# A change to a kernel

A Trainium2 kernel in Tile. Each change is traced through the code before it is run; then its result is given, and at the end why.

## The inputs

From the reference program:

~~~python
D_MODEL = 1024
BATCH = 1
SEQ = 256
DEPTH = 2
CONV_WIDTH = D_MODEL
CONV_TAPS = 3
RWKV_HEAD_DIM = 64
RWKV_WIDTH = D_MODEL
RWKV_HEADS = RWKV_WIDTH // RWKV_HEAD_DIM
RWKV_DECAY_LORA = max(32, int(round(1.8 * D_MODEL ** 0.5 / 32)) * 32)
RWKV_AAA_LORA = max(32, int(round(1.8 * D_MODEL ** 0.5 / 32)) * 32)
RWKV_MV_LORA = max(32, int(round(1.3 * D_MODEL ** 0.5 / 32)) * 32)
RWKV_GATE_LORA = max(32, int(round(0.6 * D_MODEL ** 0.8 / 32)) * 32)
RWKV_GN_EPS = 1e-5 * RWKV_HEAD_DIM
RWKV_COLS = 3 * RWKV_WIDTH + RWKV_DECAY_LORA + RWKV_AAA_LORA + RWKV_GATE_LORA
DILATED_GROUPS = ((128, 1), (512, 4), (2048, 16))
N_DIL_GROUPS = len(DILATED_GROUPS)
ATTN_HEADS_PER_GROUP = 8
ATTN_HEAD_DIM = 64
ATTN_WIDTH = N_DIL_GROUPS * ATTN_HEADS_PER_GROUP * ATTN_HEAD_DIM
ATTN_OUT_WIDTH = ATTN_HEADS_PER_GROUP * ATTN_HEAD_DIM
ATTN_BLOCK = 128
ROT_DIM = ATTN_HEAD_DIM // 4
ROPE_THETA = 500000.0
N_EXPERTS = 16
N_EXPERT_GROUPS = 4
TOP_K = 2
LN_EPS = 1e-5
~~~

The reference program's inputs, by name, type and shape:

~~~text
x: float32 [1, 256, 1024]
positions: int32 [1, 256]
ln_in_g: float32 [1024]
ln_in_b: float32 [1024]
w_in: float32 [2, 1024, 14112]
conv_w: float32 [2, 3, 1024]
rwkv_mu: float32 [2, 3360]
rwkv_w0: float32 [2, 1024]
rwkv_w2: float32 [2, 64, 1024]
rwkv_a0: float32 [2, 1024]
rwkv_a2: float32 [2, 64, 1024]
rwkv_g2: float32 [2, 160, 1024]
rwkv_v0: float32 [1, 1024]
rwkv_v1: float32 [1, 1024, 32]
rwkv_v2: float32 [1, 32, 1024]
rwkv_k_k: float32 [2, 1024]
rwkv_k_a: float32 [2, 1024]
rwkv_r_k: float32 [2, 16, 64]
rwkv_lnx_g: float32 [2, 1024]
rwkv_lnx_b: float32 [2, 1024]
p_a: float32 [2, 1024, 1024]
p_b: float32 [2, 1024, 1024]
p_c: float32 [2, 512, 1024]
w_o: float32 [2, 1024, 1024]
ln1_g: float32 [2, 1024]
ln1_b: float32 [2, 1024]
w_router: float32 [1024, 16]
router_bias: float32 [16]
w_gate: float32 [2, 16, 1024, 512]
w_up: float32 [2, 16, 1024, 512]
w_down: float32 [2, 16, 512, 1024]
ln2_g: float32 [2, 1024]
ln2_b: float32 [2, 1024]
~~~

## The kernel

This version passes the check below. Parts that the changes do not touch are left out, as marked.

~~~python
import math
import numpy as np
import concourse.bass as bass
import concourse.tile as tile
from concourse import mybir
F32 = mybir.dt.float32
F32R = mybir.dt.float32r
I32 = mybir.dt.int32
AF = mybir.ActivationFunctionType
ALU = mybir.AluOpType
AX = mybir.AxisListType
PSUM = bass.MemoryType.PSUM
D = 1024
S = 256
DEPTH = 2
KC = D // 128
NE = 16
CAP = 64
ALPHA = (2 * DEPTH) ** 0.25
LN_EPS = 1e-5
GN_EPS = 1e-5 * 64
C_DECAY = math.exp(-0.5)
GROUPS = ((128, 1), (512, 4), (2048, 16))
NEG = -1e30
FAR = 10000.0
O_GATE, O_CONV, O_RWKV, O_ATTN = 0, 3072, 6144, 9504
def _cm(v):
    return np.ascontiguousarray(v.reshape(-1, 128).T)
# ... lines 29 to 69 left out
_PCOLS = [("mu_r", 8), ("mu_k", 8), ("mu_v", 8), ("mu_l", 3), ("k_a", 8), ("w0", 8), ("a0", 8), ("v0", 8), ("k_k", 8),
          ("r_k", 8), ("lnx_g", 8), ("lnx_b", 8), ("conv", 24), ("lx_g", 8), ("lx_b", 8), ("l1_g", 8), ("l1_b", 8)]
_POFF = {}
# ... lines 73 to 76 left out
NPC = _n
NDV = _POFF["k_k"]
NPAR = 2 * NPC + KC * NE + NE
STAGES = [[(name, j) for stages in o for name, js in [stages.split()] for j in map(int, js)] for o in (
# ... lines 81 to 84 left out
    def wave(j):
        return [("w_in", O_RWKV + i * 1024 + 256 * j, 0) for i in range(3)]
    def attn(hh):
        return [("w_in", O_ATTN + i * 1536 + g * 512 + hh * 256, int(i == 2)) for g in range(3) for i in range(3)]
    def under(name, j):
        i = 0 if name == "p_a" else 2
        return [("w_in", O_GATE + i * 1024 + 256 * j, 0), (name, 256 * j, 1 if name == "p_c" else 0)]
# ... lines 92 to 103 left out
def _layout(inp):
# ... lines 105 to 128 left out
    arr["cst"], arr["cstm"] = _constants()[1]
    def tiles(w, c, rows):
        k = w.shape[0] // 128
        t = w[:, c:c + 256].reshape(k, 128, 256).transpose(1, 0, 2)
        if rows:
            return [t[:, o:o + 4].reshape(128, 1024) for o in range(0, k, 4)]
        return [t[:, :, o:o + 128].reshape(128, 1024) for o in (0, 128)]
# ... lines 136 to 141 left out
        src = {n: f[n][l] for n in ("p_a", "p_b", "p_c", "w_o")}
# ... lines 143 to 176 left out
N4, N2, NG, NP, NZ, NSM, NSS, AHEAD, AHEAD_E, SPLIT, NM, NT = 31, 19, 6, 2, 1, 12, 2, 5, 41, 2, 15, 16
AH = 4
LAG = ((0, 3, 1, 0, 1, 5, 0, 0, 0, 0, 1, 0), (1, 3, 0, 0, 0, 5, 1, 0, 2, 3, 1, 2))
class Net:
    def __init__(self, tc, ap, out, dbg=None):
        self.tc, self.nc, self.ap, self.out, self.dbg = tc, tc.nc, ap, out, dbg
        self.n = 0
    def _t(self, tag, bufs, shape, dt, name, pool=None):
        self.n += 1
        return (pool or self.sb).tile(list(shape), dt, tag=tag, bufs=bufs, name=f"{name}_{self.n}")
    def pair(self, shape, name, dt=F32):
        return [self.t4(shape, name, dt) for _ in range(2)]
    def t4(self, shape, name, dt=F32):
        return self._t("t4", N4, shape, dt, name)
    def t2(self, shape, name, dt=F32):
        return self._t("t2", N2, shape, dt, name, self.wk)
    def tg(self, shape, name, dt=F32):
        return self._t("tg", NG, shape, dt, name)
    def tp(self, shape, name):
        return self._t("tp", NP, shape, F32, name, self.wk)
    def tz(self, shape, name):
        return self._t("tz", NZ, shape, F32, name, self.wk)
    def sm(self, shape, name, dt=F32):
        return self._t("sm", NSM, shape, dt, name)
    def bank(self, name):
        self.n += 1
        return self.ps.tile([128, 512], F32, tag="b", bufs=8, name=f"{name}_{self.n}")
    def show(self, name, ap):
        if self.dbg is not None and name in self.dbg:
            for i in range(2):
                self.nc.sync.dma_start(self.dbg[name][:, i, :], ap[i])
    def c(self, name):
        i, o, w = self.coff[name]
        if i:
            return self.cstm[:, o:o + w]
        return self.cst[:, o - 128:o - 128 + w] if o else self.ident
    def pcol(self, t, l, name, j=0, w=1):
        o = l * (NDV if t is self.dv else NPC) + _POFF[name] + j
        return t[:, o:o + w]
    def rsqrt(self, v, name, tag="sm"):
        nc = self.nc
        n = v.shape[1]
        y = self._t(tag, 4 if tag == "nr" else NSM, [128, n], F32, name + "y")
        t = self.sm([128, n], name + "t")
        nc.vector.tensor_scalar(y.bitcast(I32), v.bitcast(I32), -0.5, 1597463007.0, op0=ALU.mult, op1=ALU.add)
# ... lines 222 to 229 left out
    def norm_params(self, i):
        g = self.t4([128, D], "ng")
        b = self.t4([128, D], "nb")
        n = self.ap["norms"]
        self.nc.sync.dma_start(g, n[2 * i:2 * i + 1, :].to_broadcast([128, D]))
        self.nc.sync.dma_start(b, n[2 * i + 1:2 * i + 2, :].to_broadcast([128, D]))
        return g, b
    def norm_scale(self, st, early=None):
# ... lines 238 to 242 left out
        nc.vector.tensor_scalar(v, mv[:, :, 1], LN_EPS, None, op0=ALU.add)
        if early is not None:
            early(mv)
        r = self.rsqrt(v, "ln", "nr")
        nm = self._t("nr", 4, [128, 2], F32, "nm")
        nc.vector.scalar_tensor_tensor(nm, mv[:, :, 0], -1.0, r, op0=ALU.mult, op1=ALU.mult)
        return r, nm, mv
    def to_cm(self, src):
        for pr in range(KC // 2):
            ps = self.bank("tr")
            for cc in range(2):
                for i in range(2):
                    self.nc.tensor.transpose(ps[:, cc * 256 + i * 128:cc * 256 + i * 128 + 128],
                                             src[i][:, (2 * pr + cc) * 128:(2 * pr + cc) * 128 + 128], self.c("ident"))
            yield pr, ps.rearrange("p (c t) -> p c t", c=2)
    def hilo(self, hi, lo, src, eng=None):
        r = self.nc.scalar.copy(hi, src)
        (eng or self.nc.vector).tensor_tensor(lo, src, hi.bitcast(F32), op=ALU.subtract)
        return r
    def warm(self, t, n=1):
        w = min(t.shape[1], 256)
        for _ in range(n):
            self.tc.keep_in_program_order(self.nc.tensor.matmul(self.wb[:, 0:256].rearrange("p (a b) -> p a b", b=w), self.c("ident"),
                                                                t[:, 0:w].unsqueeze(1).to_broadcast([128, 256 // w, w]), start=True, stop=True))
    def load(self, i):
        s, _, parts = self.plan[i]
        if self.mo is not None and not parts and len(self.inmo) < NM and (self.ahead < AHEAD_E or len(self.inmo) * NT <= self.int4 * NM):
            t = self._t("mo", NM, [128, s.shape[1]], F32, "mo", self.mo)
            self.inmo.add(i)
        else:
            t = self.t4([128, s.shape[1]], "raw")
            self.int4 += 1
        self.nc.sync.dma_start(t, s)
        self.loaded[i] = t
    def load_ahead(self, i, n):
        for j in range(i, min(n + self.ahead, len(self.plan))):
            if j not in self.loaded and (j < n + AHEAD or not self.plan[j][2]):
                self.load(j)
    def raw(self, i):
        self.load_ahead(i, i + 1)
        if self.mo is not None and self.ahead == AHEAD:
            j = next(j for j in range(i, len(self.plan)) if not self.plan[j][2])
            while j in self.loaded:
                j += 1
            if len(self.inmo) < NM:
                self.load(j)
        t = self.loaded[i].rearrange("p (k n) -> p k n", k=self.plan[i][1])
        self.loaded[i] = None
        if i in self.inmo:
            self.inmo.remove(i)
        else:
            self.int4 -= 1
        return t
    def next_raw(self):
        self.asked += 1
        return self.raw(self.asked - 1)
    def open_pool(self, name):
        p = self.tc.tile_pool(name=name, bufs=1)
        return p, p.__enter__()
    def split_ahead(self, eng=None, n=SPLIT + 1):
        r = []
        i = self.asked
        while i < len(self.plan) and not self.plan[i][2]:
            i += 1
        while len(self.pre) < n and i + len(self.pre) < len(self.plan) and self.plan[i + len(self.pre)][2]:
            w = self.raw(i + len(self.pre))
            hi = self.t4(w.shape, "wh", F32R)
            lo = self.t4(w.shape, "wl", F32R)
            r.append(self.hilo(hi, lo, w, eng))
            self.pre.append((hi, lo))
        return r
    def next_parts(self):
        self.split_ahead()
        self.asked += 1
        return self.pre.pop(0)
    def mm3(self, out, lh, ll, rh, rl, first, last):
        nc = self.nc
        nc.tensor.matmul(out, lh, rh, start=first, stop=False)
        nc.tensor.matmul(out, lh, rl, start=False, stop=False)
        nc.tensor.matmul(out, ll, rh, start=False, stop=last)
    def dense_w(self, x, tiles=((0, 128), (0, 128))):
        xh, xl = x
        ps = self.bank("dw")
        for c in range(2):
            if len(tiles[c]) == 0:
                continue
            o, m = tiles[c]
            if o == 0:
                wh, wl = self.next_parts()
            k = wh.shape[1]
            for kk in range(k):
                self.mm3(ps[:m, c * 256:c * 256 + 256], wh[:, kk, o:o + m], wl[:, kk, o:o + m],
                         xh[kk // 4][:, kk % 4, :], xl[kk // 4][:, kk % 4, :], kk == 0, kk == k - 1)
                if kk % 4 == 3:
                    self.pump()
        return ps
    def dense_t(self, x):
        xh, xl = x
        ps = [self.bank("dt") for _ in range(2)]
        for hf in range(2):
            wh, wl = self.next_parts()
            for i in range(2):
                t = slice(128 * i, 128 * i + 128)
                for kk in range(4):
                    self.mm3(ps[i][:, 0:256], xh[hf][:, kk, t], xl[hf][:, kk, t], wh[:, kk, :], wl[:, kk, :],
                             hf + kk == 0, hf + kk == 4)
                self.pump()
        return ps
    def pump(self):
        for g in list(self.chains):
            try:
                next(g)
            except StopIteration:
                self.chains.remove(g)
    def drain_attention(self):
        while any(g.__name__ == "attention" for g in self.chains):
            self.pump()
    def drain(self):
        while self.chains:
            self.pump()
    def shift(self, ps, l, mu, j, dst, m=128, nch=2):
        nc = self.nc
        for c in range(nch):
            z = ps[:m, c * 256:c * 256 + 256]
            d = dst[:m, c, :]
            nc.scalar.activation(d, z, AF.Identity, scale=self.pcol(self.dv, l, mu, j + c)[:m])
            nc.vector.scalar_tensor_tensor(d[:, 1:], z[:, 0:255], self.pcol(self.par, l, mu, j + c)[:m], d[:, 1:],
                                           op0=ALU.mult, op1=ALU.add)
    def sig(self, t):
        self.nc.vector.tensor_scalar(t, t, 0.5, 0.5, op0=ALU.mult, op1=ALU.add)
    def wave(self, l, w, r, k, v, lo, low, vf, yb):
# ... lines 374 to 377 left out
        xh, xl, xg, xs, xv = low
# ... lines 379 to 390 left out
        for _ in range(LAG[l][0]):
# ... lines 392 to 414 left out
        P = self.tp([128, 8, 65], "P")
        nc.gpsimd.memset(P[:, :, 0:1], 1.0)
        nc.scalar.activation(P[:, :, 1:65], cum, AF.Exp, scale=-C_DECAY)
        nc.scalar.activation(cum, cum, AF.Exp, scale=C_DECAY)
# ... lines 419 to 443 left out
        kk = self.t2([128, 2, 256], "kk")
# ... lines 445 to 462 left out
        def ch(t):
            return t.rearrange("p j (c2 par t) -> p (j c2) par t", par=2, t=64)
# ... lines 465 to 475 left out
        PC = self.sm([128, 2, 4, 2], "PC")
# ... lines 477 to 495 left out
        UV = [self.t2([128, 2, 2, 2, 64], f"UV{p}") for p in range(2)]
# ... lines 497 to 502 left out
        for _ in range(LAG[l][1]):
            yield
        Z = self.tz([128, 2, 2, 4, 128], "Z")
# ... lines 506 to 522 left out
        XE = self.t2([128, 2, 8, 32], "XE")
        X, E = XE[:, 0], XE[:, 1]
        Zx = Z.rearrange("p q j (c2 par) t -> p (q j c2) (par t)", par=2)
        def strict(u, a, b):
            o = (1 - u) * 128 + u * 64
            return Zx[64 * u + a:64 * u + a + 32, :, o + b:o + b + 32]
        TF = self.t2([128, 8, 64], "TF")
        nv = n2.rearrange("p q j c -> p (q j c)")
        def scaled(d, u, a, b):
            h = slice(64 * u + a, 64 * u + a + 32)
            nc.vector.tensor_tensor(d[h], strict(u, a, b), nv[h].unsqueeze(2).to_broadcast([32, 8, 32]), op=ALU.mult)
# ... lines 534 to 544 left out
        for _ in range(LAG[l][2]):
            yield
        TT = self.t2([128, 2, 8, 32], "TT")
        T, Tt = TT[:, 0], TT[:, 1]
        WW = self.t2([128, 2, 8, 32], "W")
        lev = self.c("lev")
        def bc(a):
            return a.unsqueeze(1).to_broadcast([128, 8, 32])
        def flat(a):
            return a.rearrange("p i t -> p (i t)")
        def below(lv):
            nc.vector.tensor_tensor(E, X, bc(lev[:, 32 * lv:32 * lv + 32]), op=ALU.mult)
        def prod(lhs, rhs, name):
            b = self.bank(name)
            for i in range(8):
                for h in range(4):
                    hs = slice(32 * h, 32 * h + 32)
                    nc.tensor.matmul(b[hs, i * 32:i * 32 + 32], lhs[hs, i, :], rhs[hs, i, :], start=True, stop=True, tile_position=(32 * h, 32 * h))
            return b[:, 0:256].rearrange("p (i t) -> p i t", t=32)
# ... lines 564 to 571 left out
        for lv in range(1, 5):
            W = WW[:, lv % 2]
# ... lines 574 to 593 left out
        W = WW[:, 1]
# ... lines 595 to 611 left out
        for _ in range(LAG[l][3]):
# ... lines 613 to 616 left out
        for c in range(4):
# ... lines 618 to 628 left out
            G = self.t2([128, 2, 64], "G")
# ... lines 630 to 665 left out
        for _ in range(LAG[l][4]):
            yield
        y8 = y.rearrange("p a b c t -> p (a b c) t")
        sm = self.sm([128, 8], "gs")
        nc.vector.tensor_reduce(sm, y8, axis=AX.X, op=ALU.add)
        nc.vector.tensor_scalar(sm, sm, -1.0 / 64, None, op0=ALU.mult)
        nc.vector.tensor_tensor(y8, y8, sm.unsqueeze(2).to_broadcast([128, 8, 64]), op=ALU.add)
# ... lines 673 to 679 left out
        nc.vector.tensor_tensor(y8, y8, rs.unsqueeze(2).to_broadcast([128, 8, 64]), op=ALU.mult)
        for _ in range(LAG[l][5]):
# ... lines 682 to 694 left out
    def router_tables(self):
        nc = self.nc
        self.gw, self.gsum = [], []
        for l in range(DEPTH):
            gw = self.const.tile([128, KC, NE], F32, name=f"gw{l}")
# ... lines 700 to 708 left out
            gsum = self.const.tile([128, 2, NE], F32, name=f"gsum{l}")
# ... lines 710 to 712 left out
    def rope_tables(self):
# ... lines 714 to 728 left out
        self.sin = self.const.tile([128, S], F32, name="sin")
        self.cos = self.const.tile([128, S], F32, name="cos")
        nc.scalar.activation(self.sin, a, AF.Sin)
        nc.scalar.activation(m, a, AF.Sin, scale=0.5)
        nc.vector.tensor_tensor(m, m, m, op=ALU.mult)
        nc.vector.tensor_scalar(self.cos, m, -2.0, 1.0, op0=ALU.mult, op1=ALU.add)
    def attention(self, l, hh, g, q, k, v, st, yc):
        nc = self.nc
        for _ in range(LAG[l][6]):
            yield
        T = []
# ... lines 740 to 750 left out
        for _ in range(LAG[l][7]):
# ... lines 752 to 755 left out
        mx = self.sm([128, 2, 2, 2], "mx")
# ... lines 757 to 774 left out
        for _ in range(LAG[l][8]):
            yield
        nm = self.sm([128, 8], "nmx")
# ... lines 778 to 793 left out
        for _ in range(LAG[l][9]):
# ... lines 795 to 808 left out
        for _ in range(LAG[l][10]):
# ... lines 810 to 828 left out
        def bc(a):
            return a.unsqueeze(2).to_broadcast([128, 8, 64])
        if g == 0:
            acc = self.t2([128, 8, 64], "acc")
            nc.vector.tensor_copy(acc, ov)
            st.append((acc, den, nm))
        else:
            dn = self.sm([128, 8], "dn")
            nc.vector.tensor_tensor(dn, den0, al, op=ALU.mult)
            nc.vector.tensor_tensor(den, dn, den, op=ALU.add)
            nc.vector.tensor_tensor(acc, acc, bc(al), op=ALU.mult)
            nc.vector.tensor_tensor(acc, acc, ov, op=ALU.add)
            st.append((acc, den, nm))
        yield
        if g == 2:
# ... lines 844 to 857 left out
            bv = b.rearrange("p (c t) -> p c t", c=2)
            self.hilo(hi[0][:, 2 * hh:2 * hh + 2, :], lo[0][:, 2 * hh:2 * hh + 2, :], bv)
            yield
    def mixer(self, l, h, vf):
        nc = self.nc
        self.ahead = AHEAD
        wk, self.wk = self.open_pool(f"wk{l}")
        self.cstm = self._t("tm", 1, self.ap["cstm"].shape, F32, "cstm", self.wk)
        src, (r, nm, mv) = h
        self.wb = self.bank("warm")
        self.warm(self.ident, 0)
        self.warm(mv.rearrange("p i n -> p (i n)"), 0 if l else 4)
        self.warm(nm, 0 if l else 4)
        h = self.pair([128, D], "h")
        for hf in range(2):
            o = slice(512 * hf, 512 * hf + 512)
            nc.scalar.activation(h[0][:, o], src[0][hf], AF.Identity, bias=nm[:, 0:1], scale=r[:, 0:1])
            nc.vector.tensor_scalar(h[1][:, o], src[1][hf], r[:, 1:2], nm[:, 1:2], op0=ALU.mult, op1=ALU.add)
        first = self.split_ahead(nc.gpsimd) if l == 0 else None
        x = (self.pair([128, 4, S], "xh", F32R), self.pair([128, 4, S], "xl", F32R))
        import contextlib
        with self.tc.issue_after(first[0].ins) if l == 0 else contextlib.nullcontext():
            for pr, ps in self.to_cm(h):
                o = slice(2 * pr % 4, 2 * pr % 4 + 2)
                t = self.t2([128, 2, 256], "xc")
                for c in range(2):
                    g, b = self.pcol(self.par, l, "lx_g", 2 * pr + c), self.pcol(self.par, l, "lx_b", 2 * pr + c)
                    if c:
                        nc.vector.tensor_scalar(t[:, c, :], ps[:, c, :], g, b, op0=ALU.mult, op1=ALU.add)
                    else:
                        nc.scalar.activation(t[:, c, :], ps[:, c, :], AF.Identity, bias=b, scale=g)
                self.hilo(x[0][pr // 2][:, o, :], x[1][pr // 2][:, o, :], t)
        self.warm(nm, 0 if l else 4)
        lA = self.t2([128, 2, 256], "lA")
        ps = self.dense_w(x, ((0, 128), (0, 128)))
        pt = self.dense_w(x, ((0, 64 if l else 32), ()))
        xh = self.t2([128, 2, 256], "xrh", F32R)
        xg = self.t2([128, 2, 256], "xg", F32R)
        xs = self.t2([128, 2, 256], "xs", F32R)
        xl, xs = xs[:, 0, :], xs[:, 1, :]
        xv = self._t("tv", 1, [128, 256], F32R, "xv", self.wk) if l else None
        def lows():
            for i in range(2):
                self.shift(ps[:, i * 256:i * 256 + 256], l, "mu_l", i, lA[:, i:i + 1, :], 128, 1)
            xt = self.t2([128, 2, 256], "xt")
            nc.gpsimd.memset(xt, 0.0)
            self.shift(pt, l, "mu_l", 2, xt[:, 0:1, :], 32, 1)
            yield
            xr = self.t2([128, 2, 256], "xr")
            nc.scalar.activation(xr[0:64, 0, :], lA[0:64, 0, :], AF.Tanh)
            nc.scalar.activation(lA[:, 1, :], lA[:, 1, :], AF.Tanh, scale=0.5)
            nc.scalar.activation(xt[0:32, 0, :], xt[0:32, 0, :], AF.Tanh, scale=0.5)
            nc.vector.tensor_copy(xr[0:64, 1, :], lA[64:128, 0, :])
            nc.vector.tensor_copy(xr[64:128, 1, :], lA[64:128, 0, :])
# ... lines 912 to 918 left out
            nc.scalar.copy(xh, xr)
            nc.scalar.copy(xg[:, 0, :], lA[:, 1, :])
            for i in (32, 64):
                nc.vector.tensor_copy(xt[i:i + 32], xt[0:32])
            yield
            for i in range(2):
                o = slice(64 * i, 64 * i + 64)
                nc.vector.tensor_tensor(xl[o], xr[o, i], xh[o, i].bitcast(F32), op=ALU.subtract)
            nc.vector.tensor_tensor(xg[:, 1, :], lA[:, 1, :], xg[:, 0, :].bitcast(F32), op=ALU.subtract)
            for i, t in enumerate((xs, xv)[:l + 1]):
                nc.scalar.copy(t, xt[:, i, :])
            yield
            for i, t in enumerate((xs, xv)[:l + 1]):
                nc.vector.tensor_tensor(t[64:96], xt[64:96, i, :], t[64:96].bitcast(F32), op=ALU.subtract)
        self.chains.append(lows())
        low = xh, xl, xg, xs, xv
        self.tc.keep_in_program_order(nc.sync.dma_start(self.cstm, self.ap["cstm"]))
        yb = self.pair([128, 4, S], "yb")
        def wave(w):
            lo = self.t4([128, 4, 256], "lo")
# ... lines 939 to 969 left out
        def two(ps):
            return ps.rearrange("p (c t) -> p c t", c=2)
        def gate():
            ps = self.dense_w(x)
            t = self.tg([128, 2, 256], "gate")
            nc.scalar.activation(t, two(ps), AF.Tanh, scale=0.5)
            return t
        def under(t, ps, m):
            nc.vector.scalar_tensor_tensor(t, t, 1.0, two(ps), op0=ALU.add, op1=ALU.mult)
            if m is not None:
                nc.vector.tensor_tensor(t, m, t, op=ALU.add)
            return t
# ... lines 982 to 1003 left out
        for n, (what, j) in enumerate(STAGES[l]):
# ... lines 1005 to 1015 left out
            elif what == "attn":
                if not yc:
                    yc = ([self.t4([128, 4, 256], "ych", F32R)], [self.t4([128, 4, 256], "ycl", F32R)])
                attn(j, yc)
            else:
                if what == "p_c":
                    self.drain_attention()
                t = gate()
                m[j] = under(t, self.dense_w(ya) if what == "p_a" else self.dense_w(yc, ((0, 128), (128, 128))), m[j])
        gb = [gate() for _ in range(4)]
        self.drain()
        ybs = (self.pair([128, 4, S], "ybh", F32R), self.pair([128, 4, S], "ybl", F32R))
        for i in range(2):
            self.hilo(ybs[0][i], ybs[1][i], yb[i])
        wk.__exit__(None, None, None)
        mo, self.mo = self.open_pool(f"mo{l}")
        self.mo_pool = mo
        mm = (self.pair([128, 4, S], "mh", F32R), self.pair([128, 4, S], "ml", F32R))
        h = self.pair([128, D], "h")
        for i in range(2):
            nc.sync.dma_start(h[i], self.hsave[l, i])
        g, b = self.norm_params(2 * l)
        for j in range(4):
            o = slice(2 * j % 4, 2 * j % 4 + 2)
            mh, ml = mm[0][j // 2][:, o, :], mm[1][j // 2][:, o, :]
            t = under(gb[j], self.dense_w(ybs), m[j])
            nc.scalar.activation(mh, t, AF.Copy, scale=0.5)
            nc.vector.scalar_tensor_tensor(ml, t, 0.5, mh.bitcast(F32), op0=ALU.mult, op1=ALU.subtract)
            if j < 2:
# ... lines 1045 to 1049 left out
        def block(j, ps):
# ... lines 1051 to 1056 left out
            for cc in range(2):
                for i in range(2):
                    nc.tensor.transpose(b[:, cc * 256 + i * 128:cc * 256 + i * 128 + 128],
                                        h[i][:, (2 * j + cc) * 128:(2 * j + cc) * 128 + 128], self.c("ident"))
            hc = self.tg([128, 2, 256], "hc")
            nc.scalar.copy(hc.rearrange("p a b -> p (a b)"), b)
            self.last_hc = hc.rearrange("p a b -> p (a b)")
# ... lines 1064 to 1070 left out
        self.drain()
        self.wb = self.bank("warm")
        self.warm(self.last_hc, 4)
        lg = self.sm([128, 2, NE], "lg")
        def centred(mv):
            for i in range(2):
                nc.vector.scalar_tensor_tensor(lg[:, i, :], gsum[:, 0, :], mv[:, i, 0:1], lb[i][:, 0:NE], op0=ALU.mult, op1=ALU.subtract)
        r, nm, _ = self.norm_scale(st, centred)
        for i in range(2):
            nc.vector.scalar_tensor_tensor(lg[:, i, :], lg[:, i, :], r[:, i:i + 1], gsum[:, 1, :], op0=ALU.mult, op1=ALU.subtract)
        return h, r, nm, lg
    def moe(self, l, u, r, nm, lg):
        nc = self.nc
        self.ahead = AHEAD_E
        nc.scalar.activation(u[0], u[0], AF.Identity, bias=nm[:, 0:1], scale=r[:, 0:1])
        nc.gpsimd.tensor_scalar(u[1], u[1], r[:, 1:2], nm[:, 1:2], op0=ALU.mult, op1=ALU.add)
        self.load_ahead(self.asked, self.asked)
        def s16(n):
            return self.sm([128, 2, NE], n)
        def s2(n):
            return self.sm([128, 2], n)
        def b16(a):
            return a.unsqueeze(2).to_broadcast([128, 2, NE])
        V = nc.vector
        self.warm(lg.rearrange("p i e -> p (i e)"), 1)
        mx = s2("mx")
        V.tensor_reduce(mx, lg, axis=AX.X, op=ALU.min)
        sm = s2("sm")
        ex = s16("ex")
        for i in range(2):
            nc.scalar.activation(ex[:, i, :], lg[:, i, :], AF.Exp, bias=mx[:, i:i + 1], scale=-1.0, accum_out=sm[:, i:i + 1])
        sel = s16("sel")
        for i in range(2):
            V.scalar_tensor_tensor(sel[:, i, :], self.rbias, sm[:, i:i + 1], ex[:, i, :], op0=ALU.mult, op1=ALU.add)
        def before(a, n, name):
            d = self._t("sq", 2, [128, n, 4, 4], F32, name)
            V.tensor_tensor(d, a.unsqueeze(2).to_broadcast([128, n, 4, 4]), a.unsqueeze(3).to_broadcast([128, n, 4, 4]), op=ALU.subtract)
            d16 = d.rearrange("p n a b -> p n (a b)")
            V.tensor_tensor(d16, d16, self.c("before").unsqueeze(1).to_broadcast([128, n, 16]), op=ALU.is_gt)
            c = self.sm([128, n, 4], name)
            V.tensor_reduce(c, d, axis=AX.X, op=ALU.add)
            return c
        self.warm(sel.rearrange("p i e -> p (i e)"), 1)
        sv = sel.rearrange("p i (g e) -> p (i g) e", e=4)
        ce = before(sv, 8, "ce")
        self.warm(ce.rearrange("p i e -> p (i e)"), 1)
        t = self.sm([128, 8, 4], "two")
        V.scalar_tensor_tensor(t, ce, 1.5, sv, op0=ALU.is_lt, op1=ALU.mult)
        self.warm(t.rearrange("p i e -> p (i e)"), 1)
        gs = self.sm([128, 2, 4], "gs")
        V.tensor_reduce(gs.rearrange("p i g -> p (i g)"), t, axis=AX.X, op=ALU.add)
        cg = before(gs, 2, "cg").rearrange("p i g -> p (i g)").unsqueeze(2).to_broadcast([128, 8, 4])
        mask = s16("mask")
        mv = mask.rearrange("p i (g e) -> p (i g) e", e=4)
        V.scalar_tensor_tensor(mv, cg, 4.0, ce, op0=ALU.mult, op1=ALU.add)
        V.tensor_scalar(mv, mv, 1.5, None, op0=ALU.is_lt)
        rb = self.bank("rk")
        m32 = mask.rearrange("p i e -> p (i e)")
        nc.tensor.matmul(rb[:, 0:2 * NE], self.c("tri"), m32, start=True, stop=False)
        nc.tensor.matmul(rb[:, NE:2 * NE], self.c("ones"), mask[:, 0, :], start=False, stop=True)
        rr = s16("rr")
        V.scalar_tensor_tensor(rr, mask, -FAR, rb[:, 0:2 * NE].rearrange("p (i e) -> p i e", i=2), op0=ALU.mult, op1=ALU.add)
        io = self.c("place").unsqueeze(1).to_broadcast([128, 4, 64])
        def places(g):
            o = self.tg([128, 2, 4, 64], "O", F32R)
            e = slice(4 * g, 4 * g + 4)
            for i in range(2):
                V.tensor_tensor(o[:, i], io, rr[:, i, e].unsqueeze(2).to_broadcast([128, 4, 64]), op=ALU.is_equal)
            return o
        self.warm(rr.rearrange("p i e -> p (i e)"), 0)
        nxt = places(0)
        comb = s16("comb")
        V.tensor_tensor(comb, ex, mask, op=ALU.mult)
        V.tensor_reduce(sm, comb, axis=AX.X, op=ALU.add)
        V.reciprocal(sm, sm)
        V.tensor_scalar(sm, sm, 0.5, None, op0=ALU.mult)
        V.tensor_tensor(comb, comb, b16(sm), op=ALU.mult)
        cb = self.bank("cn")
        nc.tensor.matmul(cb[:, 0:2 * NE], self.c("ones"), m32, start=True, stop=True)
        ct = self.sm([128, NE], "ct")
        V.tensor_copy(ct, cb[:, 0:NE])
        V.tensor_tensor(ct, ct, cb[:, NE:2 * NE], op=ALU.add)
        cnt = self.sm([128, 1], "cnt")
        V.tensor_reduce(cnt, ct, axis=AX.X, op=ALU.max)
        cnti = self.sm([128, 1], "cnti", I32)
        V.tensor_copy(cnti, cnt)
        pick = self.pick
        for i in range(2):
            wh, wl = (pick[:, (1 - i) * (128 + 2 * NE) + NE * j:(1 - i) * (128 + 2 * NE) + NE * j + NE] for j in range(2))
            self.hilo(wh, wl, comb[:, i, :])
        over = s16("over")
        V.scalar_tensor_tensor(over, rr, CAP - FAR, comb, op0=ALU.is_ge, op1=ALU.mult)
        acc = [[self.bank("acc") for _ in range(2)] for _ in range(2)]
        def gather(O, xg, k):
            b = self.bank("g")
            for kk in range(2):
                parts = [(t[i], i) for t in (us or (u,)) for i in range(2)]
                for n, (t, i) in enumerate(parts):
                    o = O[:, i].rearrange("p e t -> p (e t)")
                    nc.tensor.matmul(b[:, kk * 256:kk * 256 + 256], t[:, (k + kk) * 128:(k + kk) * 128 + 128],
                                     o if us else o.bitcast(F32), start=(n == 0), stop=(n == len(parts) - 1))
            for kk in range(2):
                d = xg[k // 4][:, (k + kk) % 4, :, :].rearrange("p a t -> p (a t)")
                sc, bi = self.pcol(self.par, l, "l1_g", k + kk), self.pcol(self.par, l, "l1_b", k + kk)
                if kk:
                    V.tensor_scalar(d, b[:, 256:512], sc, bi, op0=ALU.mult, op1=ALU.add)
                else:
                    nc.scalar.activation(d, b[:, 0:256], AF.Identity, bias=bi, scale=sc)
        def rows(O, p, pp, ot, cs):
            n = 2 * NE
            b = self.bank("ot")
            for i in range(2):
                o = O[:, i, 2 * pp:2 * pp + 2, :].rearrange("p e t -> p (e t)")
                nc.tensor.matmul(b[:, 128 * i:128 * i + 128 + n], o, pick[:, n * (1 - i):n * (1 - i) + 128 + n], start=(i == 0), stop=(i == 1), skip_group_check=True)
            V.tensor_copy(ot[:, pp, :].rearrange("p (a t) -> p a t", a=2), b[:, 0:256 + 2 * n].rearrange("p (a t) -> p a t", a=2)[:, :, 0:128])
            for e in range(2):
                h = slice(64 * e, 64 * e + 64)
                w = b[h, 128:128 + n].rearrange("p (a e) -> p e a", a=2)[:, 2 * p + 2 * pp + e, :]
                V.tensor_reduce(cs[h, pp:pp + 1], w, axis=AX.X, op=ALU.add)
        def back(p, hf, ot, yy):
            for i in range(2):
                for y in yy:
                    nc.tensor.matmul(acc[i][hf], ot[:, p % 2, i * 128:i * 128 + 128], y, start=(p == 0 and y is yy[0]),
                                     stop=(p == NE // 2 - 1 and y is yy[1]))
        st = self.sm([128, 2, 2, 6], "st")
        def stats(hf):
            for i in range(2):
                V.bn_stats(st[:, i, hf, :], acc[i][hf])
        us = None
        xg = self.pair([128, 4, 2, 128], "xg")
        for k in range(0, AH, 2):
            gather(nxt, xg, k)
        late = None
        def alpha(hf):
            for part in us:
                for i in range(2):
                    nc.tensor.matmul(acc[i][hf], pick[:, 2 * NE:2 * NE + 128], part[i][:, hf * 512:hf * 512 + 512], start=False, stop=False)
        for p in range(NE // 2):
            if p == NE // 2 - 1:
                most = nc.values_load(cnti[0:1, 0:1], min_val=0, max_val=S)
                for i in range(2):
                    nc.scalar.activation(us[0][i], u[i], AF.Copy, scale=ALPHA)
                    V.scalar_tensor_tensor(us[1][i], u[i], ALPHA, us[0][i].bitcast(F32), op0=ALU.mult, op1=ALU.subtract)
            gu = [self.bank("gu") for _ in range(2)]
            for what in range(2):
                b = gu[what]
                for k in range(KC):
                    if k % 2 == 0:
                        raw = [self.next_raw() for _ in range(2)]
                        if p == 0 and what == 0 and k + AH < KC:
                            gather(nxt, xg, k + AH)
                        elif p == 0 and what == 0 and us is None:
                            us = (self.pair([128, D], "uh", F32R), self.pair([128, D], "ul", F32R))
                            for i in range(2):
                                self.hilo(us[0][i], us[1][i], u[i])
                    if what and k == 4 and p % 2 == 0:
                        rows(nxt, p, 1, ot, cs)
                        if p + 2 < NE // 2:
                            nxt, xn = places(p // 2 + 1), self.pair([128, 4, 2, 128], "xg")
                    for e in range(2):
                        nc.tensor.matmul(b[64 * e:64 * e + 64, :], xg[k // 4][:, k % 4, p % 2, 64 * e:64 * e + 64], raw[e][:, k % 2, :],
                                         start=(k == 0), stop=(k == KC - 1))
                if what == 0:
                    if late is not None:
                        back(*late)
                    if p % 2 == 0:
                        ot, cs = self.tg([128, 2, 256], "OT", F32R), self.sm([128, 2], "cs")
                        rows(nxt, p, 0, ot, cs)
            if p == NE // 2 - 2:
                for i in range(2):
                    for n, op in zip(gb, (ALU.mult, ALU.add)):
                        nc.gpsimd.tensor_tensor(u[i], u[i], n, op=op)
            t = self.tg([128, 512], "th")
            nc.scalar.activation(t, gu[0], AF.Tanh, scale=0.5)
            V.scalar_tensor_tensor(t, t, 1.0, gu[0], op0=ALU.add, op1=ALU.mult)
            V.tensor_tensor(t, t, gu[1], op=ALU.mult)
            more = p + 2 - p % 2 < NE // 2
            if more:
                gather(nxt, xn, p % 2 * 4)
            elif p == NE // 2 - 1:
                alpha(0)
            b = self.bank("ht")
            for k in range(4):
                nc.tensor.transpose(b[:, k * 128:k * 128 + 128], t[:, k * 128:k * 128 + 128], self.c("ident"))
            ht = self.tg([128, 4, 128], "hT")
            nc.scalar.copy(ht.rearrange("p a b -> p (a b)"), b)
            if more:
                gather(nxt, xn, p % 2 * 4 + 2)
            if p == NE // 2 - 1:
                alpha(1)
            if p == NE // 2 - 3:
                gb = self.norm_params(1 + 2 * l)
            yy = []
            for hf in range(2):
                b = self.bank("db")
                for k in range(4):
                    if k % 2 == 0:
                        raw = [self.next_raw() for _ in range(2)]
                    if p == NE // 2 - 1 and hf and k == 2:
                        back(p, 0, ot, yy[0])
                        stats(0)
                        self.mo = None
                        self.split_ahead(n=2)
                    for e in range(2):
                        nc.tensor.matmul(b[64 * e:64 * e + 64, :], ht[:, k, 64 * e:64 * e + 64], raw[e][:, k % 2, :],
                                         start=(k == 0), stop=(k == 3))
                yh, yl = self.tg([128, 512], "yh", F32R), self.tg([128, 512], "yl", F32R)
                w = cs[:, p % 2:p % 2 + 1]
                last = nc.scalar.activation(yh, b, AF.Copy, scale=w)
                V.scalar_tensor_tensor(yl, b, w, yh.bitcast(F32), op0=ALU.mult, op1=ALU.subtract)
                yy.append((yh, yl))
            if p < NE // 2 - 1:
                back(p, 0, ot, yy[0])
            late = p, 1, ot, yy[1]
            if p % 2:
                xg = xn
        back(*late)
        stats(1)
        with self.tc.If(most > CAP):
            self.rest(l, acc, over, u, [t.rearrange("p k a t -> p k (a t)") for t in xg], [w.rearrange("p k n -> p (k n)") for w in raw],
                      (t, ht))
            stats(0)
            stats(1)
        self.mo_pool.__exit__(None, None, None)
        return acc, self.norm_scale(st)
    def rest(self, l, acc, over, u, uc, bufs, half):
        nc = self.nc
        for k in range(KC):
            b = self.bank("ru")
            for i in range(2):
                nc.tensor.transpose(b[:, 128 * i:128 * i + 128], u[i][:, 128 * k:128 * k + 128], self.c("ident"))
            nc.scalar.copy(uc[k // 4][:, k % 4, :], b[:, 0:S])
        nc.sync.dma_start(self.ovd.rearrange("e p i -> p i e"), over)
        with self.tc.For_i(0, NE, 1) as e:
            oe = self.sm([128, 2], "oe")
            nc.sync.dma_start(oe, self.ovd[bass.ds(e, 1)].rearrange("a p i -> p (a i)"))
            def part(w, k):
                t = bufs[self.turn]
                self.turn = 1 - self.turn
                nc.sync.dma_start(t, self.ap["we"][l, bass.ds(e, 1), w].rearrange("a p n -> p (a n)"))
                return t.rearrange("p (k n) -> p k n", k=k)
            for i in range(2):
                gu = []
                for what in range(2):
                    b = self.bank("rg")
                    for k in range(KC):
                        if k % 2 == 0:
                            w = part(4 * what + k // 2, 2)
                        nc.tensor.matmul(b, uc[k // 4][:, k % 4, 128 * i:128 * i + 128], w[:, k % 2, :], start=(k == 0), stop=(k == KC - 1))
                    gu.append(b)
                t, ht = half
                nc.scalar.activation(t, gu[0], AF.Tanh, scale=0.5)
                nc.vector.scalar_tensor_tensor(t, t, 1.0, gu[0], op0=ALU.add, op1=ALU.mult)
                nc.vector.tensor_tensor(t, t, gu[1], op=ALU.mult)
                b = self.bank("rh")
                for k in range(4):
                    nc.tensor.transpose(b[:, k * 128:k * 128 + 128], t[:, k * 128:k * 128 + 128], self.c("ident"))
                nc.scalar.copy(ht.rearrange("p a b -> p (a b)"), b)
                for hf in range(2):
                    b = self.bank("rd")
                    for k in range(4):
                        if k % 2 == 0:
                            w = part(8 + 2 * hf + k // 2, 2)
                        nc.tensor.matmul(b, ht[:, k, :], w[:, k % 2, :], start=(k == 0), stop=(k == 3))
                    nc.vector.tensor_scalar(t, b, oe[:, i:i + 1], None, op0=ALU.mult)
                    nc.vector.tensor_tensor(acc[i][hf], t, acc[i][hf], op=ALU.add)
    def build(self, serial=False, layers=DEPTH):
        nc, tc, ap = self.nc, self.tc, self.ap
        self.serial = serial
        self.chains, self.pre, self.turn = [], [], 0
        with tc.tile_pool(name="const", bufs=1) as self.const, tc.tile_pool(name="sb", bufs=1) as self.sb, \
                tc.tile_pool(name="ps", bufs=1, space=PSUM) as self.ps:
            h = self.pair([128, D], "h")
            for i in range(2):
                nc.sync.dma_start(h[i], ap["x"][128 * i:128 * i + 128, :])
            self.coff, cst = _constants()
            self.ident = self.const.tile([128, 128], F32, name="ident")
            nc.sync.dma_start(self.ident, ap["cst"][:, 0:128])
            self.par = self.const.tile([128, NPAR], F32, name="par")
            nc.sync.dma_start(self.par, ap["par"])
            self.cst = self.const.tile([128, cst[0].shape[1] - 128], F32, name="cst")
            nc.sync.dma_start(self.cst, ap["cst"][:, 128:])
            self.plan, self.loaded, self.asked, self.ahead = [], {}, 0, AHEAD
            self.mo, self.inmo, self.int4 = None, set(), 0
            for l in range(DEPTH):
                o = 0
# ... lines 1357 to 1368 left out
            self.pick = self.const.tile([128, 128 + 4 * NE], F32R, name="pick")
            nc.scalar.copy(self.pick[:, 2 * NE:2 * NE + 128], self.ident)
            self.dv = self.const.tile([128, DEPTH * NDV], F32, name="dv")
# ... lines 1372 to 1384 left out
            self.hsave = nc.dram_tensor("hsave", (DEPTH, 2, 128, D), F32).ap()
            self.ovd = nc.dram_tensor("ovd", (NE, 128, 2), F32).ap()
            vf = nc.dram_tensor("vfirst", (128, KC, S), F32).ap()
# ... lines 1388 to 1400 left out
_IN = ["x", "pos", "cst", "cstm", "par", "wm", "wl", "lo", "lov", "we", "norms"]
def kernel(**inputs):
    import concourse.bacc as bacc
    from concourse.bass_utils import run_bass_kernel_spmd
    arr = _layout(inputs)
    nc = bacc.Bacc("TRN2", target_bir_lowering=False, num_devices=1)
    aps = {n: nc.dram_tensor(f"in_{n}", arr[n].shape, mybir.dt.from_np(arr[n].dtype), kind="ExternalInput").ap() for n in _IN}
    out = nc.dram_tensor("out_h", (S, D), F32, kind="ExternalOutput").ap()
    with tile.TileContext(nc) as tc:
        Net(tc, aps, out).build()
    r = run_bass_kernel_spmd(nc, [{f"in_{n}": arr[n] for n in _IN}], core_ids=[0])
    return r.results[0]["out_h"].reshape(1, S, D)
~~~

## The check

Each version is built for the chip and then run in the instruction-level simulator with its race detector on. The run must end, and the outputs must be finite and agree with the reference within bounds. A version can fail by a data race, a semaphore race, a deadlock, NaN or inf, wrong values, a read of memory that it has not written, or a refusal by the build. The simulator fills memory that was never written with NaN and refuses most reads of bytes that still belong to an earlier tile. Tile gives a tile its slot at its first write; tiles of one tag take their slots in the order in which the code first writes them, while other ready work may be reordered; a deadlock over slots is found when the kernel is built.

## Change 1, to the kernel above

~~~diff
--- before.py
+++ after.py
@@ -266,7 +266,7 @@
                                                                 t[:, 0:w].unsqueeze(1).to_broadcast([128, 256 // w, w]), start=True, stop=True))
     def load(self, i):
         s, _, parts = self.plan[i]
-        if self.mo is not None and not parts and len(self.inmo) < NM and (self.ahead < AHEAD_E or len(self.inmo) * NT <= self.int4 * NM):
+        if self.mo is not None and not parts and len(self.inmo) < NM and (self.ahead == AHEAD or len(self.inmo) * NT <= self.int4 * NM):
             t = self._t("mo", NM, [128, s.shape[1]], F32, "mo", self.mo)
             self.inmo.add(i)
         else:
@@ -867,13 +867,16 @@
         self.wb = self.bank("warm")
         self.warm(self.ident, 0)
         self.warm(mv.rearrange("p i n -> p (i n)"), 0 if l else 4)
-        self.warm(nm, 0 if l else 4)
         h = self.pair([128, D], "h")
         for hf in range(2):
             o = slice(512 * hf, 512 * hf + 512)
             nc.scalar.activation(h[0][:, o], src[0][hf], AF.Identity, bias=nm[:, 0:1], scale=r[:, 0:1])
-            nc.vector.tensor_scalar(h[1][:, o], src[1][hf], r[:, 1:2], nm[:, 1:2], op0=ALU.mult, op1=ALU.add)
-        first = self.split_ahead(nc.gpsimd) if l == 0 else None
+            last = nc.vector.tensor_scalar(h[1][:, o], src[1][hf], r[:, 1:2], nm[:, 1:2], op0=ALU.mult, op1=ALU.add)
+        if l == 0:
+            first = self.split_ahead(nc.gpsimd, 1)
+        else:
+            with self.tc.issue_after(last.ins):
+                self.split_ahead(n=1)
         x = (self.pair([128, 4, S], "xh", F32R), self.pair([128, 4, S], "xl", F32R))
         import contextlib
         with self.tc.issue_after(first[0].ins) if l == 0 else contextlib.nullcontext():
@@ -1081,7 +1084,7 @@
         return h, r, nm, lg
     def moe(self, l, u, r, nm, lg):
         nc = self.nc
-        self.ahead = AHEAD_E
+        self.ahead = AHEAD_E - 7
         nc.scalar.activation(u[0], u[0], AF.Identity, bias=nm[:, 0:1], scale=r[:, 0:1])
         nc.gpsimd.tensor_scalar(u[1], u[1], r[:, 1:2], nm[:, 1:2], op0=ALU.mult, op1=ALU.add)
         self.load_ahead(self.asked, self.asked)
@@ -1098,7 +1101,7 @@
         sm = s2("sm")
         ex = s16("ex")
         for i in range(2):
-            nc.scalar.activation(ex[:, i, :], lg[:, i, :], AF.Exp, bias=mx[:, i:i + 1], scale=-1.0, accum_out=sm[:, i:i + 1])
+            last_ex = nc.scalar.activation(ex[:, i, :], lg[:, i, :], AF.Exp, bias=mx[:, i:i + 1], scale=-1.0, accum_out=sm[:, i:i + 1])
         sel = s16("sel")
         for i in range(2):
             V.scalar_tensor_tensor(sel[:, i, :], self.rbias, sm[:, i:i + 1], ex[:, i, :], op0=ALU.mult, op1=ALU.add)
@@ -1130,15 +1133,19 @@
         nc.tensor.matmul(rb[:, NE:2 * NE], self.c("ones"), mask[:, 0, :], start=False, stop=True)
         rr = s16("rr")
         V.scalar_tensor_tensor(rr, mask, -FAR, rb[:, 0:2 * NE].rearrange("p (i e) -> p i e", i=2), op0=ALU.mult, op1=ALU.add)
+        last_o = [None]
         io = self.c("place").unsqueeze(1).to_broadcast([128, 4, 64])
         def places(g):
             o = self.tg([128, 2, 4, 64], "O", F32R)
             e = slice(4 * g, 4 * g + 4)
             for i in range(2):
-                V.tensor_tensor(o[:, i], io, rr[:, i, e].unsqueeze(2).to_broadcast([128, 4, 64]), op=ALU.is_equal)
+                last_o[0] = V.tensor_tensor(o[:, i], io, rr[:, i, e].unsqueeze(2).to_broadcast([128, 4, 64]), op=ALU.is_equal)
             return o
-        self.warm(rr.rearrange("p i e -> p (i e)"), 0)
         nxt = places(0)
+        us = (self.pair([128, D], "uh", F32R), self.pair([128, D], "ul", F32R))
+        with self.tc.issue_after(last_ex.ins), self.tc.issue_after(last_o[0].ins):
+            for i in range(2):
+                self.hilo(us[0][i], us[1][i], u[i])
         comb = s16("comb")
         V.tensor_tensor(comb, ex, mask, op=ALU.mult)
         V.tensor_reduce(sm, comb, axis=AX.X, op=ALU.add)
@@ -1161,14 +1168,13 @@
         over = s16("over")
         V.scalar_tensor_tensor(over, rr, CAP - FAR, comb, op0=ALU.is_ge, op1=ALU.mult)
         acc = [[self.bank("acc") for _ in range(2)] for _ in range(2)]
-        def gather(O, xg, k):
-            b = self.bank("g")
-            for kk in range(2):
-                parts = [(t[i], i) for t in (us or (u,)) for i in range(2)]
-                for n, (t, i) in enumerate(parts):
-                    o = O[:, i].rearrange("p e t -> p (e t)")
-                    nc.tensor.matmul(b[:, kk * 256:kk * 256 + 256], t[:, (k + kk) * 128:(k + kk) * 128 + 128],
-                                     o if us else o.bitcast(F32), start=(n == 0), stop=(n == len(parts) - 1))
+        def gather(O, b, k, kks=range(2), parts=range(2)):
+            for kk in kks:
+                for part in parts:
+                    for i in range(2):
+                        nc.tensor.matmul(b[:, kk * 256:kk * 256 + 256], us[part][i][:, (k + kk) * 128:(k + kk) * 128 + 128],
+                                         O[:, i].rearrange("p e t -> p (e t)"), start=(kk + part + i == 0), stop=(part + i == 2), skip_group_check=True)
+        def gathered(xg, b, k):
             for kk in range(2):
                 d = xg[k // 4][:, (k + kk) % 4, :, :].rearrange("p a t -> p (a t)")
                 sc, bi = self.pcol(self.par, l, "l1_g", k + kk), self.pcol(self.par, l, "l1_b", k + kk)
@@ -1196,10 +1202,13 @@
         def stats(hf):
             for i in range(2):
                 V.bn_stats(st[:, i, hf, :], acc[i][hf])
-        us = None
         xg = self.pair([128, 4, 2, 128], "xg")
-        for k in range(0, AH, 2):
-            gather(nxt, xg, k)
+        first = [(self.bank("g"), k) for k in range(0, AH, 2)]
+        for b, k in first:
+            gather(nxt, b, k, parts=(0,))
+        for b, k in first:
+            gather(nxt, b, k, parts=(1,))
+            gathered(xg, b, k)
         late = None
         def alpha(hf):
             for part in us:
@@ -1208,6 +1217,7 @@
         for p in range(NE // 2):
             if p == NE // 2 - 1:
                 most = nc.values_load(cnti[0:1, 0:1], min_val=0, max_val=S)
+            if p == NE // 2 - 2:
                 for i in range(2):
                     nc.scalar.activation(us[0][i], u[i], AF.Copy, scale=ALPHA)
                     V.scalar_tensor_tensor(us[1][i], u[i], ALPHA, us[0][i].bitcast(F32), op0=ALU.mult, op1=ALU.subtract)
@@ -1218,25 +1228,24 @@
                     if k % 2 == 0:
                         raw = [self.next_raw() for _ in range(2)]
                         if p == 0 and what == 0 and k + AH < KC:
-                            gather(nxt, xg, k + AH)
-                        elif p == 0 and what == 0 and us is None:
-                            us = (self.pair([128, D], "uh", F32R), self.pair([128, D], "ul", F32R))
-                            for i in range(2):
-                                self.hilo(us[0][i], us[1][i], u[i])
-                    if what and k == 4 and p % 2 == 0:
-                        rows(nxt, p, 1, ot, cs)
-                        if p + 2 < NE // 2:
+                            bg = self.bank("g")
+                            gather(nxt, bg, k + AH)
+                            gathered(xg, bg, k + AH)
+                    if k == 4 and p % 2 == 0:
+                        if what == 0:
+                            ot, cs = self.tg([128, 2, 256], "OT", F32R), self.sm([128, 2], "cs")
+                        rows(nxt, p, what, ot, cs)
+                        if what and p + 2 < NE // 2:
                             nxt, xn = places(p // 2 + 1), self.pair([128, 4, 2, 128], "xg")
                     for e in range(2):
                         nc.tensor.matmul(b[64 * e:64 * e + 64, :], xg[k // 4][:, k % 4, p % 2, 64 * e:64 * e + 64], raw[e][:, k % 2, :],
                                          start=(k == 0), stop=(k == KC - 1))
                 if what == 0:
-                    if late is not None:
+                    if p == 0:
+                        self.ahead = AHEAD_E
+                    elif p < NE // 2 - 2:
                         back(*late)
-                    if p % 2 == 0:
-                        ot, cs = self.tg([128, 2, 256], "OT", F32R), self.sm([128, 2], "cs")
-                        rows(nxt, p, 0, ot, cs)
-            if p == NE // 2 - 2:
+            if p == NE // 2 - 4:
                 for i in range(2):
                     for n, op in zip(gb, (ALU.mult, ALU.add)):
                         nc.gpsimd.tensor_tensor(u[i], u[i], n, op=op)
@@ -1246,19 +1255,24 @@
             V.tensor_tensor(t, t, gu[1], op=ALU.mult)
             more = p + 2 - p % 2 < NE // 2
             if more:
-                gather(nxt, xn, p % 2 * 4)
-            elif p == NE // 2 - 1:
-                alpha(0)
+                k = p % 2 * 4
+                bg = [self.bank("g") for _ in range(2)]
+                gather(nxt, bg[0], k)
+                gathered(xn, bg[0], k)
+                gather(nxt, bg[1], k + 2, (0,))
+            else:
+                alpha(p % 2)
             b = self.bank("ht")
             for k in range(4):
                 nc.tensor.transpose(b[:, k * 128:k * 128 + 128], t[:, k * 128:k * 128 + 128], self.c("ident"))
             ht = self.tg([128, 4, 128], "hT")
             nc.scalar.copy(ht.rearrange("p a b -> p (a b)"), b)
             if more:
-                gather(nxt, xn, p % 2 * 4 + 2)
-            if p == NE // 2 - 1:
-                alpha(1)
-            if p == NE // 2 - 3:
+                gather(nxt, bg[1], k + 2, (1,))
+                gathered(xn, bg[1], k + 2)
+            else:
+                back(*late)
+            if p == NE // 2 - 5:
                 gb = self.norm_params(1 + 2 * l)
             yy = []
             for hf in range(2):
@@ -1269,8 +1283,6 @@
                     if p == NE // 2 - 1 and hf and k == 2:
                         back(p, 0, ot, yy[0])
                         stats(0)
-                        self.mo = None
-                        self.split_ahead(n=2)
                     for e in range(2):
                         nc.tensor.matmul(b[64 * e:64 * e + 64, :], ht[:, k, 64 * e:64 * e + 64], raw[e][:, k % 2, :],
                                          start=(k == 0), stop=(k == 3))
@@ -1285,6 +1297,7 @@
             if p % 2:
                 xg = xn
         back(*late)
+        self.mo = None
         stats(1)
         with self.tc.If(most > CAP):
             self.rest(l, acc, over, u, [t.rearrange("p k a t -> p k (a t)") for t in xg], [w.rearrange("p k n -> p (k n)") for w in raw],
~~~

### Trace

1. Hunks in order.
 - `load`: the test `self.ahead < AHEAD_E` becomes `self.ahead == AHEAD`; tags `mo` (15) and `t4` (31).
 - `mixer`: one `warm` removed; `split_ahead(nc.gpsimd, 1)` for l=0; for l=1 a new `split_ahead(n=1)` under `issue_after(last.ins)`; `t4`.
 - `moe` start: `self.ahead = AHEAD_E - 7`, so 34.
 - `last_ex` and `last_o` named; a zero-count `warm` removed; `us` (4 `t4` tiles) made before the gathers.
 - `gather` split into `gather(O, b, k, kks, parts)` and `gathered`; one bank `b`, one start per bank.
 - The first two gathers use both parts in two passes.
 - The scaling of `us` moves from p=7 to p=6; `values_load` stays.
 - `rows(nxt, p, 0, ...)`, with the new OT/cs, moves to `k == 4` of what=0 (`tg`, `sm`).
 - `back(*late)` moves for p=6 and 7; `ahead` returns to 41 at p=0; the u affine moves to p=4, `norm_params` to p=3.
 - `alpha(p % 2)` at p=6, 7; two `g` banks before `ht`.
 - The split at the end of `moe` is removed; `self.mo = None` goes after the last `back`.

2. The `load` test. In the mixer `ahead` is 5: old and new both true. In `moe`, 34 would have passed the old test; the new one is false, so the ratio still governs. `raw`'s own extra load needs `ahead == AHEAD`, false in `moe`. The last `next_raw` stands before the old `self.mo = None` line, so no additional load can now see `self.mo` set. Parts tiles never enter `mo`. Closed.

3. Mixer splits. At l=0 `pre` is empty, n=1 gives one pair, so `first[0]` exists and is a `scalar.copy`. At l=1 `pre` is empty too, since the moe split is gone; `next_parts` calls `split_ahead()` with n=3, which tops up. `last` is a vector instruction bound in the loop. The edge reaches only vector work, namely the lo subtraction, which does not feed `h`. `asked` stands at the first tile of layer 1, so raw indices match the weights. No cycle arises. The removed `warm` wrote only scratch in `wb`.

4. Who writes `us` before the first gather? `hilo(us[0][i], us[1][i], u[i])` for both i, after u[0] (scalar) and u[1] (gpsimd) are normalised. The edges: copies after `last_ex` on the scalar engine, subtractions after `last_o[0]` on the vector engine. `places(0)` has already run, so `last_o[0]` is not None. Neither instruction reads `us`. O and `us` are both F32R, so the matmul operands agree. Closed.

5. Does one start per bank give right sums? With full ranges: kk=0, part 0, i=0 has start and clears the bits of the whole bank across all four quadrants; the Trainium skill's PSUM page gives the zero region as the bank times the written quadrants. Then (0,0,1), (0,1,0), (0,1,1) add in columns 0:256. kk=1 begins with clear bits in 256:512: (1,0,0) overwrites, the other three add. In the two-pass form part 0 does kk=0 and 1, then part 1 adds all four. `stop` is at part=1, i=1, and `skip_group_check=True` covers the column groups. Could (1,0,0) run before the start? It reads the same `us[0][0]` and O[:,0] as the start, so it is not ready sooner and comes later in the queue. Matmuls keep program order on the engine. `gathered` reads both halves after all matmuls.

6. Do k coverage and xg hold? Before the loop k=0, 2 fill xg[0]. At p=0, what=0, k=0 and 2 gather 4 and 6, filling xg[1], first read at k=4. For xn: p even gathers k=0 and 2, p odd gathers 4 and 6. p=5 has 5+2-1=6<8, the last; p=6 has 8<8, false. So xn is complete at each swap.

7. Is `us` overwritten too early? Its scaling is at p=6; the last gather reads it at p=5. u becomes u*g+b at p=4, with gb made at p=3, and gathers no longer read u. So scaling at p=6 reads the affine u, as the old order did. `alpha(0)` at p=6 and `alpha(1)` at p=7 follow it. `acc` was started at p=0 for hf=0 and by late at p=1 for hf=1, so start=False adds.

8. `back` calls: at p=0 late is None and the branch sets `ahead`. p=1..5 call it after what=0; p=6 and 7 call it in the `else`; the last follows the loop. Each late tuple is used once. For acc[i][1] the stop comes in the last one, after `alpha(1)`.

9. `tg`, six slots. p even, k=4: O, old OT, late yh, yl, new OT make 5. At p=6 O is dead after `rows(..., 1)`; old OT, yh, yl, new OT, th, hT make 6, and hT needs no further slot before `back(*late)` frees three. Afterwards OT, hT, yh, yl, then yh, yl make 6 at most. At p=7 th and hT stay for `rest`: OT, late yh, yl, th, hT make 5; after the backs, OT, th, hT, yh, yl make 5. For p=1..5: O, OT and two yh/yl pairs make 6, hT being freed by the second down product. It fits.

10. `t4`, 31 slots, the tight place. At `moe` start 34 tiles run ahead, and the first raw makes 35: 15 in mo, 20 in t4; with u 2, us 4, xg 2 that is 28. After the switch to 41, at xn[0] in p=0: tiles 16..56 outstanding, 26 in t4; plus u 2, us 4, xg 2, xn 1 make 35. Four must be freed by later products that do not need xn. If mixer fills mo with tiles 0..14, the new pattern puts 35..42 and 50..56 in mo, so p=0's down tiles 16..23 are all t4: enough.

11. xn[1] at p=1: 26+2+4+1+1 = 34, three needed from tiles 40..47. 43..47 are t4: five. On that fill the old run put 42..56 in mo, so only 40 and 41 were t4; there the up products for k<4, needing only xn[0], could free 57 onward by reordering. The new pattern needs less of that. On the same fill, at p=3 the mo runs are 77..84 and 92..98: 88..91 free four. At p=5, tiles 141..143 free three. Tight, without a cycle. The exact mixer fill rests partly on lines left out of `_order`.

12. Banks, eight. Late in p=1: acc 4, gu 2, g 2 make 8; `ht` waits for gu, which the th chain releases without touching ht or g. If g waits for xn, ht and db still use gu's two banks, so down products proceed and free `t4`. At p=6, 7 there is no g. `rows` inside the gu accumulation has its own bank, evacuated at once. Engines: gpsimd touches only SBUF.

13. `cs` is written by `rows` for pp=0 and 1 before the column p%2 is read at the end of p and p+1. `sm` gains no longer-lived tile. `stats(0)` still follows `back(7, 0)`, `stats(1)` the last `back`. Values match the old kernel up to hi/lo rounding in the first group; router logits are untouched.

14. Weighing: no read before its writer, no lost sum, no extra pool demand beyond the old peak. The riskiest new accesses are the two-pass gather in one bank, closed by `start=(kk + part + i == 0)` coming first in the queue, and the `t4` pressure after `self.ahead = AHEAD_E`, closed by down products that need no xn. A slot deadlock is the main remaining doubt; the forecast is a pass.

Verdict before the run: it passes the check (chance of passing: 77 in 100).

### Result

The version read memory that it had not written, or went out of bounds.

~~~text
RuntimeError: Attempt to read data for sbuf tensor xg_1158_8228 (id: 856) accessed memory that's potentially conflicting with
  - raw_1080_7995 (line 186, 
~~~

## Trying a fix

The message says that a read of `xg_1158_8228` touched bytes conflicting with `raw_1080_7995`, from line 186; the rest is cut. Change 1 sets `k = p % 2 * 4` before the gathers, but `for k in range(4)` around the `ht` transposes rebinds `k` to 3. The later `gather(nxt, bg[1], k + 2, (1,))` and `gathered(xn, bg[1], k + 2)` therefore use 5. For even p, chunks 5 and 6 are written instead of 2 and 3; for odd p, 5 and 6 instead of 6 and 7. The matmul at k=2 of p=2 then reads an unwritten chunk of xg[0]. The repair must keep the base across that loop, so the base takes its own name, `kg`, at all its uses. Recomputing it afterwards would also do, but repeats it. No other printed line of the change repeats this slip.

~~~diff
--- before.py
+++ after.py
@@ -1256,9 +1256,9 @@
             more = p + 2 - p % 2 < NE // 2
             if more:
-                k = p % 2 * 4
+                kg = p % 2 * 4
                 bg = [self.bank("g") for _ in range(2)]
-                gather(nxt, bg[0], k)
-                gathered(xn, bg[0], k)
-                gather(nxt, bg[1], k + 2, (0,))
+                gather(nxt, bg[0], kg)
+                gathered(xn, bg[0], kg)
+                gather(nxt, bg[1], kg + 2, (0,))
             else:
                 alpha(p % 2)
@@ -1269,6 +1269,6 @@
             nc.scalar.copy(ht.rearrange("p a b -> p (a b)"), b)
             if more:
-                gather(nxt, bg[1], k + 2, (1,))
-                gathered(xn, bg[1], k + 2)
+                gather(nxt, bg[1], kg + 2, (1,))
+                gathered(xn, bg[1], kg + 2)
             else:
                 back(*late)
~~~

With `kg` kept, even p writes chunks 0 to 3 and odd p writes 4 to 7, so every xn is complete before its swap. In `bg[1]`, kk=0 and kk=1 now use the same base, and the one start still comes first. xn[1] is first written at odd p instead of even p, which changes the order of slot claims in `t4`. No tile or bank is added, so a newly exposed slot deadlock or a hidden later fault is the lesser risk. Chance of passing: 87 in 100.

The patched version passed the check.

The run confirms that restoring the base closes the refused read: the patched version builds, runs to the end and agrees with the reference within the check's bounds. It was not run on a chip. The rename cures the fault, adds no order and gives up no part of the change. The two edits form one rename and were tested only together. The forecast's slot deadlock did not appear.

## Why change 1 failed

The rule that decides is the checker's: most reads of bytes that still belong to an earlier tile are refused, this one among them. Before the change, the second gather spelled `p % 2 * 4 + 2` out afresh, so the transpose loop could not move it.

A chip would be harmed too (not run): chunks 2, 3 and 7 would be stale bytes multiplied as activations, and chunk 5 would end with chunk 6's sums.

The trace in hindsight. Step 6 went wrong: "p even gathers k=0 and 2, p odd gathers 4 and 6." and "So xn is complete at each swap." It took `k + 2` from the value assigned above and did not follow `k` through `for k in range(4):`, printed between the two gathers.

Step 5 checked the full-range and the pre-loop two-pass gathers, but not the gather split around `ht`. There `(0,)` and `(1,)` are positional and so bind to `kks`, not `parts`: the bank is split by column half, with both parts in each half. With one base this is a sound split, since the start still comes first, and the patched version keeps it.

Step 11 puts `xn[1]`'s first write at p=1; in the failing version `gathered` writes it at p=0. Step 13's "Values match the old kernel up to hi/lo rounding in the first group" and step 14's "no read before its writer, no lost sum" fall with step 6: the sums of chunks 3 and 7 are never formed for the later groups, and those of chunk 2 go to chunk 5's place. The slot deadlock left as main doubt did not occur: the failing version was built and ran as far as the read, and the patched version passes.

To carry over. When a change replaces a repeated index expression by a variable, follow that name through every loop between its assignment and its last use. A Python `for` over the same name leaves its last value behind.
